# A change to a kernel

A Trainium2 kernel in raw Bass. Each change is traced through the code before it is run; then its result is given, and at the end why.

## The inputs

From the reference program:

~~~python
D_MODEL = 1024
BATCH = 1
SEQ = 512
DEPTH = 1
GRID_W = 64
CTX_LEN = 256
HEAD_DIM = 64
ATT_W = D_MODEL // 2
NA_HEADS = ATT_W // HEAD_DIM
NA_ROWS_MAX = 8
NA_COLS = 16
NA_QCOLS = 16
SG_W = D_MODEL // 4
SG_GROUPS = 4
SG_CHUNK = 128
CV_W = D_MODEL // 4
CV_GROUPS = 4
CV_KERNEL = 31
MIX_W = ATT_W + SG_W + CV_W
N_IN = 3 * ATT_W + 2 * SG_W + 2 * CV_W
D_FF = 256 * ((8 * D_MODEL // 3 + 255) // 256)
FFN_KERNEL = 3
EPS = 1e-6
NEG_INF = -1e30
ATT_HEADS = 8
ATT_WIDTH = ATT_HEADS * HEAD_DIM
CONV_GROUPS = 8
CONV_WIDTH = D_MODEL - ATT_WIDTH
CONV_K = 3
FFN_CONV_K = 3
D_FF_2 = 2816
Q_BLOCK = 128
RMS_EPS = 1e-6
IN_COLS = 3 * ATT_WIDTH + 3 * CONV_WIDTH + 2 * D_MODEL
IN_SPLITS = (ATT_WIDTH, 2 * ATT_WIDTH, 3 * ATT_WIDTH,
             3 * ATT_WIDTH + CONV_WIDTH, 3 * ATT_WIDTH + 2 * CONV_WIDTH,
             3 * ATT_WIDTH + 3 * CONV_WIDTH, 3 * ATT_WIDTH + 3 * CONV_WIDTH + D_MODEL)
_drawn_inputs = setup_inputs
def setup_inputs(seed=0):
    out = dict(first_inputs(seed))
    for name, value in second_inputs(seed + 1).items():
        if name != "x":
            out[name + "_2"] = value
    return out
def setup_inputs(seed=0):
    import zlib
    import numpy as np
    out = dict(_drawn_inputs(seed))
    spreads = {}
    factors = {'norm1_g': 2.992,
     'na_rpb': 4.91,
     'sg_norm_g': 6.116,
     'sg_norm_b': 8.0,
     'sg_b': 3.152,
     'cv_b': 8.0,
     'cv_norm_g': 18.297,
     'cv_norm_b': 40.027,
     'ffn_conv_b': 21.477,
     'norm2_g': 6.006}
    for name, (base, spread) in spreads.items():
        noise = np.random.default_rng([zlib.crc32(name.encode()), seed]).standard_normal(out[name].shape)
        drawn = base * np.exp(spread * noise) if base else spread * noise
        out[name] = __import__('jax').numpy.asarray(drawn.astype(out[name].dtype))
    for name, factor in factors.items():
        out[name] = (out[name] * factor).astype(out[name].dtype)
    return out
~~~

## The kernel

This version passes the check below. Parts that the changes do not touch are left out, as marked.

~~~python
from contextlib import ExitStack
import numpy as np
import concourse.bass as bass
from concourse import mybir
from concourse.alu_op_type import AluOpType as ALU
F32 = mybir.dt.float32
F32R = mybir.dt.float32r
ACT = mybir.ActivationFunctionType
AX = mybir.AxisListType
P = 128
D = 1024
KC = D // P
# ... lines 13 to 40 left out
COLUMN_SIZES = [
    ("ada_b", 6 * KC), ("ada_b4", 4 * KC), ("norm1_g2", 2 * KC), ("norm2_g", KC), ("final_norm_g", KC),
# ... lines 43 to 71 left out
OUT_SPLIT = 5
# ... lines 73 to 80 left out
class Loads:
    def __init__(self, io):
        self.io, self.load, self.tile_load, self.where, self.first, self.n_rows = io, [], [], [], {}, EARLY_ROWS
    def row(self):
        self.load.append(("row", self.io["ada_rows"][self.n_rows, :, :], SLOT, self.n_rows))
        self.n_rows += 1
    def tile(self, group, src, n, k0, count):
        self.first.setdefault(group, len(self.tile_load))
        self.tile_load.append(len(self.load))
        self.where.append((k0, count, n))
        self.load.append(("tile", src, n, len(self.tile_load) - 1))
    def block(self, group, name, o):
        w = self.io[name]
        at = 0
        for n in split_sizes(w.shape[2]):
            self.tile(group, w[o, :, at:at + n, :], n * P, at, n)
            at += n
    def wide(self, group, name, t):
        w = self.io[name]
        self.tile(group, w[t, :, :, :], w.shape[2] * w.shape[3], t * w.shape[2], w.shape[2])
def load_order(io):
    l = Loads(io)
    for t in range(KC // 2):
        l.wide("v", "w_v", t)
    for group, name, o in (
            ("g0", "w_cv", 1), ("a0", "w_cv", 0), ("k0", "w_k", 0), ("q0", "w_q", 0), ("g1", "w_cv", 3), ("a1", "w_cv", 2),
            ("k1", "w_k", 1), ("q1", "w_q", 1), ("v0", "w_sg_v", 0), ("v1", "w_sg_v", 1), ("k2", "w_k", 2), ("q2", "w_q", 2),
            ("u0", "w_sg_u", 0), ("u1", "w_sg_u", 1), ("k3", "w_k", 3), ("q3", "w_q", 3)):
        l.block(group, name, o)
        if "k1" in l.first and group != "k3":
            l.row()
# ... lines 112 to 121 stand in the diff
        l.block("up", "w_ffn_up", f)
        l.block("up", "w_ffn_up", FC + f)
        if l.n_rows < 4 * KC and f >= 2:
            l.row()
    for o in range(KC):
        l.block("down", "w_ffn_down", o)
    for o in range(2 * AC):
        l.block("qk2", "w_qk2", o)
    for t in range(4):
        l.wide("v2", "w_v2", t)
    for kind, *of in BETWEEN:
        if kind == "conv":
            l.block("between", "w_conv3", 3 * of[0] + of[1])
        else:
            l.block("between", "w_gates2", of[0])
    for o in range(KC):
        l.block("merge", "w_gates2", KC + o)
        l.block("merge", "w_att2", o)
        l.block("merge", "w_convb2", o)
    for o in range(KC):
        l.block("out2", "w_out2", o)
# ... lines 143 to 149 left out
def mixer_order(first):
# ... lines 151 to 178 left out
    for o in range(OUT_SPLIT):
# ... lines 180 to 225 left out
def two_blocks(nc, io, out):
    with ExitStack() as whole:
        def sb(stack, name, shape, dt=F32):
            return stack.enter_context(nc.sbuf_tensor(name, shape, dt))
        def semaphore(name):
            return whole.enter_context(nc.semaphore(name))
        x = sb(whole, "x_res", [P, KC, T])
        h_hi = sb(whole, "h_hi", [P, KC, T], F32R)
# ... lines 234 to 237 left out
        mod = sb(whole, "mod", [P, 6 * KC])
        gain = sb(whole, "gain", [P, KC])
        squares = sb(whole, "squares", [P, 2, T])
        normed = sb(whole, "normed", [P, 2, T])
        exact = sb(whole, "exact", [P, 2, T])
# ... lines 243 to 320 left out
        def cols_of(name):
            at, n = COLUMNS[name]
            return cols[:, at:at + n]
# ... lines 324 to 333 left out
        probs, probs_t = (squares, normed), (exact, probs_more)
# ... lines 335 to 344 left out
        loads = load_order(io)
        W = loads.first
        N_TILES = len(loads.tile_load)
# ... lines 348 to 356 left out
        row_load = [i for i, entry in enumerate(loads.load) if entry[0] == "row"]
        MIXER, STEPS = mixer_order(W), stick_order()
        s_c, s_cols, s_consts, s_crow, s_xc, s_sg_small, s_vmid, s_out = (
            semaphore(f"in_{n}") for n in ("c", "cols", "consts", "crow", "xc", "sg_small", "vmid", "out"))
# ... lines 361 to 366 left out
        s_used = semaphore("tile_used")
# ... lines 368 to 382 left out
        class NormSems:
            def __init__(self, at, **others):
                self.square, self.add, self.sum, self.root, self.factor, self.spread = (
                    Count(*of) for of in zip(norm_sems[at], norm_base[at]))
                for i, (n, counted) in enumerate(NORM_COUNTS.items()):
# ... lines 388 to 402 left out
        h_ctx.plain, h_ctx.exact, h_ctx.hi, h_ctx.lo = (Count(semaphore(f"context_{n}"), 0) for n in ("plain", "exact", "hi", "lo"))
        s_factor, s_factor_ctx, s_xn, s_mods, s_gains, s_mod = (
            semaphore(n) for n in ("factor", "factor_ctx", "x_normed", "mods", "gains", "mod"))
        s_cv_gate, s_cv_in, s_tap_v = (semaphore(n) for n in ("cv_gate", "cv_in", "tap_v"))
        s_gelu_v, s_gelu_u, s_sg_turned, s_sg_copied, s_sg_centred, s_sg_root, s_sg_ready, s_sg_mixed, s_sg_done = (
            semaphore(n) for n in ("gelu_v", "gelu_u", "sg_turned", "sg_copied", "sg_centred", "sg_root", "sg_ready",
                                   "sg_mixed", "sg_done"))
        s_k_sum, s_k, s_v_sum, s_v, s_q = (semaphore(n) for n in ("k_sum", "k", "v_sum", "v", "q"))
        s_scores, s_max, s_exp, s_recip, s_probs, s_over, s_copied, s_values = (
            semaphore(n) for n in ("scores", "max", "exp", "recip", "probs", "over", "copied", "values"))
        s_gmean, s_gsquare, s_gcentred, s_groot, s_gfactor, s_gspread, s_gnorm, s_cv_out = (
            semaphore(n) for n in ("g_mean", "g_square", "g_centred", "g_root", "g_factor", "g_spread", "g_norm", "cv_out"))
        s_att, s_mix_hi, s_mix_lo, s_x1, s_late = (semaphore(n) for n in ("att", "mix_hi", "mix_lo", "x1", "late_out"))
        s_up_centre, s_up_conv, s_up_silu, s_up_act, s_a_hi, s_a_lo = (
            semaphore(n) for n in ("up_centre", "up_conv", "up_silu", "up_act", "a_hi", "a_lo"))
        s_x1f, s_x1n, s_down_half = semaphore("x1_ffn"), semaphore("x1_normed"), Count(s_late, OUT_SPLIT + 1)
        s_out2_half = Count(s_late, OUT_SPLIT + 2)
        s_minus, s_qk2, s_v2_sum, s_v2 = (semaphore(n) for n in ("minus", "qk2", "v2_sum", "v2"))
        s_zsum, s_third, s_zabs, s_zexp, s_zln, s_spf, s_sp, s_zall, s_zexpw, s_zval, s_gate_raw = (
            semaphore(f"stick_{n}") for n in ("scores", "third", "abs", "exp", "ln", "softplus", "sp", "sums", "weights", "values", "gate"))
        s_cc, s_ccx, s_cc_centre, s_ccb, s_cnv_hi, s_cnv_lo, s_att_hi, s_att_lo = (
            semaphore(n) for n in ("cc", "ccx", "cc_centre", "ccb", "cnv_hi", "cnv_lo", "att_hi", "att_lo"))
        s_gate_a, s_gate_c, s_ga, s_gc, s_m_sum, s_m_hi, s_m_lo = (
            semaphore(n) for n in ("gate_a", "gate_c", "gated_a", "gated_c", "merged", "m_hi", "m_lo"))
        s_y, s_yn, s_x2_v = (semaphore(n) for n in ("y", "y_normed", "x2_v"))
        s_x1_total, s_cross, s_cross_add, s_x2_total = (semaphore(n) for n in ("x1_total", "cross", "cross_add", "x2_total"))
        s_up2_centre, s_up2_conv, s_up2_gelu, s_up2_act, s_a2_hi, s_a2_lo = (
            Count(sem, FC) for sem in (s_up_centre, s_up_conv, s_up_silu, s_up_act, s_a_hi, s_a_lo))
        s_y2_half, s_last, s_last_sq, s_last_add, s_last_sum, s_last_root, s_last_f, s_last_spread = (
            semaphore(n) for n in ("y2_half", "last", "last_square", "last_add", "last_sum", "last_root", "last_factor",
                                   "last_spread"))
        s_y2, s_yn2, s_x3 = Count(s_y, OUT_UNITS), Count(s_yn, 2 * KC), Count(s_x2_v, 2 * KC)
        STICK_PARTS = (slice(0, 2), slice(2, STICK))
        def stick_place(n, j):
            return {0: (n, 0), 1: (2 + n, 0), 2: (4, n * 2 * P), 3: (2 + n, 3 * P)}[j]
        def stick_columns(n, j, t=None):
            b, at = stick_place(n, j)
            return b, slice(at + ((j if t is None else t) - j) * P, at + (TT - j) * P)
        VALUES_BANK, BETWEEN_BANKS = STICK, NORM_BANKS
# ... lines 442 to 448 stand in the diff
        TAP_PRODUCTS = 124
        PAIRS = [(c, b) for c in range(AC) for b in range(CBLK)]
        def last_two_bank(n, half):
            return 2 * half + n
        def piece(half, k):
            i = KC * half + k
            return normed[:, i // 2 % 2, HALVES[i % 2]]
        OUTPUT_UNITS = [(o, slice(0, T)) for o in range(KC - 3)] + [(o, HALVES[half]) for half in range(2) for o in range(KC - 3, KC)]
        Y_SQUARES, CROSS, SCALED_SQUARES = range(3)
        totals = [exact[:, 0, :], products[:, 0, :], products[:, 1, :]]
        parts_of = [exact[:, 1, :], products[:, 2, :], products[:, 3, :]]
        def added_before(u):
            return sum(1 for v in range(1, u) if OUTPUT_UNITS[v][0] < KC - 1)
        def early_at(i):
            slot = EARLY_SLOTS[i]
            return early[:, slot, :, :], (s_early[slot], 16 * EARLY_SLOTS[:i + 1].count(slot))
        def tensor_program(e):
            freed = {}
            def free(b):
                if b in freed:
                    e.wait_ge(*freed[b])
# ... lines 470 to 476 left out
            def linear_steps(t, n_tiles, b, src_hi, src_lo, ready=None, need=None):
                for i in range(n_tiles):
                    k0, count, _ = loads.where[t + i]
# ... lines 480 to 494 left out
            def side_by_side(t, banks, src_hi, src_lo, ready, need=None):
                parts = [tile_of(t + i) for i in range(2)]
                k0, count, _ = loads.where[t]
# ... lines 498 to 506 left out
            def half_steps(t, b, half, src_hi, src_lo, at=0, order=range(KC), ready=None, need=None, done=None):
                hi, lo = tile_of(t)
                tok = HALVES[half]
                for j, k in enumerate(order):
# ... lines 511 to 578 left out
            def values_high(k, banks, src, ready):
# ... lines 580 to 584 left out
                for n, b in enumerate(banks):
# ... lines 586 to 589 left out
                for n, b in enumerate(banks):
                    e.matmul(bank[b][:, :], src[:, k, n * P:(n + 1) * P], lo[:, w], start=False, stop=False)
            def values_low(k, banks, src, ready):
# ... lines 593 to 595 left out
                for n, b in enumerate(banks):
# ... lines 597 to 625 left out
            norm_sum(n_ctx, k_ctx[:, 0, :], squares[:, 0, 0:CTX], CT)
# ... lines 627 to 672 left out
            def out_product(o, t, j, b, chunks):
                hi, lo = tile_of(t)
                if j == 0:
                    free(b)
                e.wait_ge(s_mix_lo, j + 1)
                k, w = OUT_ORDER[j], slice(j * P, (j + 1) * P)
                done = product(bank[b][:, :], hi[:, w], lo[:, w], h_hi[:, k, :], h_lo[:, k, :], j == 0, j == chunks - 1)
                if j == chunks - 1:
                    done.then_inc(s_used, 1)
            def scores(i):
# ... lines 683 to 688 left out
                for n, part in enumerate((low, high)):
                    e.matmul(bank[n][:, 0:ROWS * SPAN], q_loc[part, c, b * P:(b + 1) * P], k_loc[part, c, span], start=True, stop=True)
                for n, part in enumerate((low, high)):
# ... lines 692 to 703 left out
            def weighted(i):
# ... lines 705 to 713 left out
                for s, v in enumerate(values):
                    for n, part in enumerate((low, high)):
# ... lines 716 to 720 left out
                if b == CBLK - 1:
                    freed[ob] = (s_att, c + 1) if c < 2 else (s_mix_lo, KC - AC + c + 1)
# ... lines 723 to 757 left out
            def group_spread(c, b):
                free(b)
                e.wait_ge(s_gfactor, 1)
                for t in range(TT):
                    for g, part in enumerate((low, high)):
# ... lines 763 to 767 left out
            for kind, *of in MIXER:
                if kind == "scores":
                    scores(*of)
                elif kind == "turn":
                    turn_over(*of)
                elif kind == "values":
                    weighted(*of)
                elif kind == "product":
                    own_product(*of)
                elif kind == "context":
                    context_product(*of)
                elif kind == "sg_turn":
                    gate_turned(*of)
                elif kind == "sg_mix":
                    gate_mixed(*of)
                elif kind == "mean":
                    group_mean(*of)
                elif kind == "group_square":
                    group_squares(of[1])
                elif kind == "group_spread":
                    group_spread(*of)
                elif kind == "out":
                    o, t, j, b, last = of
# ... lines 791 to 806 stand in the diff
                e.wait_ge(*n_two.add.at(KC - 1 + 2 * half))
                sum_over_partitions(b, exact[:, 0, tok], NT, True, True).then_inc(n_two.sum.sem, 1)
            def second_spread(half):
                b, at = NORM_BANKS[half], NT * half
                e.wait_ge(*n_two.factor.at(half + 1))
                spread(b, rstd[:, at:at + NT], NT).then_inc(n_two.spread.sem, 1)
                freed[b] = h_two.plain.at(KC * (half + 1))
            for n, o in enumerate(LAST_TWO):
                half_linear(W["full1"] + n, last_two_bank(n, 0), 0, h_hi, h_lo, order=OUT_ORDER, done=s_late)
                freed[last_two_bank(n, 0)] = (s_x1, 2 * OUT_SPLIT + 2 + n)
            for n, o in enumerate(LAST_TWO):
                steps = half_steps(W["full1"] + n, last_two_bank(n, 1), 1, h_hi, h_lo, order=OUT_ORDER, done=s_used)
                for j, _ in enumerate(steps):
                    if (n, j) == (0, 5):
                        second_sum(0)
                    elif (n, j) == (1, 0):
                        second_spread(0)
                freed[last_two_bank(n, 1)] = (s_x1, 2 * OUT_SPLIT + 4 + n)
            def second_ready(half, k):
                return h_two.lo.chunk(KC * half + k)
            turn = UP_TURN
            tiles, places = [W["up"] + n for n in range(3)], [(turn + n) % 6 for n in range(3)]
# ... lines 829 to 843 left out
            def down_half(half):
                b, tok = (turn + half) % 6, HALVES[half]
                free(b)
                for t in range(W["down"] + 3 * (KC - 1), W["down"] + 3 * KC):
                    k0, count, _ = loads.where[t]
# ... lines 849 to 898 left out
            for i in range(4):
                k0, count, _ = loads.where[W["v2"] + i]
                hi, lo = tile_of(W["v2"] + i)
                for t, b in enumerate(v_banks):
# ... lines 903 to 911 left out
            for t, b in enumerate(v_banks):
# ... lines 913 to 944 left out
            def stick_sums(c):
                every = slice(0, T)
                e.wait_ge(s_sp, 4 * c + 2)
                for b in (0, 1):
                    add_up(b, every, tri, b, every)
                e.wait_ge(s_sp, 4 * c + 4)
                for b in (2, 3, 4):
                    add_up(b, every, tri, b, every)
# ... lines 953 to 960 left out
            def stick_values(c):
# ... lines 962 to 964 left out
                for j in range(TT):
                    for n, part in enumerate((low, high)):
# ... lines 967 to 1019 left out
            def output_spreads(half):
# ... lines 1021 to 1023 left out
                for n, norm in enumerate((n_post, n_four)):
# ... lines 1025 to 1028 left out
            for u in range(KC - 3, OUT_UNITS):
                o, half = (u, 0) if u < KC else (u - 3, 1)
                b = (turn + o) % 6
                for j, _ in enumerate(half_steps(W["out2"] + o, b, half, m_hi, m_lo, done=s_used if half else s_late)):
# ... lines 1033 to 1060 left out
            def last_product(half, i):
                t = W["down2"] + 3 * o + i
                k0, count, _ = loads.where[t]
# ... lines 1064 to 1074 left out
            def last_sums(half):
# ... lines 1076 to 1080 left out
                sum_over_partitions(b, squares[:, half, 0:HALF], NT, False, True).then_inc(s_last_sum, 1)
# ... lines 1082 to 1095 left out
        def scalar_program(e):
            kept = 0
            def prepare(upto):
                nonlocal kept
                for t in range(kept, min(upto, N_TILES)):
                    i, n = loads.tile_load[t], loads.where[t][2]
                    e.wait_ge(s_raw[i % RAW], 16 * (i // RAW + 1))
                    (hi, _), last = kept_at(t)
                    if last >= 0:
                        e.wait_ge(s_used, last + 1)
                    e.activation(hi[:, 0:n], raw[:, i % RAW, 0:n], ACT.Copy).then_inc(s_hi, 1)
                kept = max(kept, upto)
# ... lines 1108 to 1138 left out
            for k in range(KC):
                e.wait_ge(s_x[k // 2], 16)
                square(n_one, k, x[:, k, :], exact[:, 0, :], squares[:, (k - 1) % 2, :])
# ... lines 1142 to 1145 left out
            prepare(1)
            modulated(0)
            modulated(1)
            prepare(2)
            e.wait_ge(s_xc, 16)
            for k in range(KC):
                if k == 5:
                    modulated(2)
                square(n_ctx, k, xc[:, k, :], k_ctx[:, 0, :], squares[:, (k - 1) % 2, 0:CTX])
            modulated(3)
            root(n_ctx, CT)
            prepare(3)
# ... lines 1158 to 1168 left out
            prepare(4)
# ... lines 1170 to 1175 left out
            prepare(W["g0"] + 2)
# ... lines 1177 to 1195 left out
            prepare(W["g0"] + 3)
# ... lines 1197 to 1224 left out
            def after_product(group, t, b):
# ... lines 1226 to 1241 left out
                prepare(t + 4)
# ... lines 1243 to 1255 left out
            for kind, *of in MIXER:
# ... lines 1257 to 1269 left out
                elif kind == "product":
# ... lines 1271 to 1275 left out
                    if (group, last) == ("q3", True):
                        for n, src in enumerate((q_loc[:, 0, :], q_loc[:, 1, :], sg_out[:, 0, :], sg_out[:, 1, :])):
# ... lines 1278 to 1282 left out
                elif kind == "context":
                    group, t, j, b, last = of
                    if last:
                        take_context_keys(int(group[1]), t, b)
                        prepare(t + 4)
# ... lines 1288 to 1296 left out
                elif kind == "group_spread":
                    c, b = of
                    e.wait_ge(s_gnorm, c + 1)
                    e.activation(cv_acc[:, c, :], cv_acc[:, c, :], ACT.Silu, scale=col("cv_norm_g", c),
                                 bias=col("cv_norm_b", c)).then_inc(s_cv_out, 1)
                    e.wait_ge(s_cv_out, c + 1)
                    split_hi(cv_acc[:, c, :], h_hi[:, AC + SC + c, :], s_mix_hi)
                elif kind == "out":
                    o, t, j, b, last = of
                    if last:
                        prepare(t + 4)
            def x1_square(n, count, src, dst):
                e.wait_ge(s_x1, count)
                if n >= 3:
                    e.wait_ge(*n_two.add.at(min(n, KC - 1) - 2))
                e.activation(dst, src, ACT.Square).then_inc(n_two.square.sem, 1)
            def second_root(half):
                at = NT * half
                e.wait_ge(*n_two.sum.at(half + 1))
                e.activation(std[:, at:at + NT], bank[NORM_BANKS[half]][:, 0:NT], ACT.Sqrt, scale=1.0 / D,
                             bias=col("eps")).then_inc(n_two.root.sem, 1)
            def second_hi(half, k):
# ... lines 1319 to 1329 stand in the diff
                x1_square(KC - 2 + n, 2 * OUT_SPLIT + 2 + n, x[:, o, HALVES[0]], squares[:, 1 - n, HALVES[0]])
            second_root(0)
            prepare(W["up"] + 2)
            x1_square(KC, 2 * OUT_SPLIT + 4, x[:, LAST_TWO[0], HALVES[1]], squares[:, 1, HALVES[1]])
            e.wait_ge(s_mod, 2)
            for k in range(3):
                second_hi(0, k)
            x1_square(KC + 1, 2 * OUT_SPLIT + 5, x[:, LAST_TWO[1], HALVES[1]], squares[:, 0, HALVES[1]])
            for k in range(3, 6):
                second_hi(0, k)
            second_root(1)
            e.preload_act_table(ACT.Silu)
            prepare(W["up"] + 3)
            for k in range(6, KC):
                second_hi(0, k)
            for k in range(KC):
                second_hi(1, k)
            for f in range(FC):
                prepare(W["up"] + 2 * f + 4)
                e.wait_ge(s_used, W["up"] + 2 * f + 1)
                if f >= 2:
                    e.wait_ge(s_a_lo, f - 1)
# ... lines 1352 to 1358 left out
                prepare(W["up"] + 2 * f + 5)
            e.preload_act_table(ACT.Sqrt)
            def third_square(half):
# ... lines 1362 to 1364 left out
                e.activation(squares[:, 1, tok], x[:, KC - 1, tok], ACT.Square, scale=both_gains[:, KC - 1:KC]).then_inc(n_three.square.sem, 1)
                e.wait_ge(*n_final.add.at(KC - 2))
                e.activation(squares[:, 0, tok], x[:, KC - 1, tok], ACT.Square).then_inc(n_final.square.sem, 1)
# ... lines 1368 to 1375 left out
            for o in range(KC - 1):
                prepare(min(W["down"] + 3 * o + 5, W["qk2"]))
                if o == 0:
                    e.wait_ge(s_mod, 5)
# ... lines 1380 to 1382 left out
                square(n_final, o, x[:, o, :], exact[:, 0, :], squares[:, 0, :], 1)
                square(n_three, o, x[:, o, :], exact[:, 1, :], squares[:, 1, :], 1, both_gains[:, o:o + 1])
            prepare(W["qk2"])
# ... lines 1386 to 1388 left out
            for k in range(KC):
                third_hi(0, k)
                if k == 1:
                    prepare(W["qk2"] + 1)
                elif k == 2:
                    prepare(W["qk2"] + 2)
                elif k == 3:
                    third_square(1)
                elif k == 4:
                    prepare(W["qk2"] + 3)
# ... lines 1399 to 1408 left out
            for c in range(2 * AC):
                prepare(W["qk2"] + c + 3)
# ... lines 1411 to 1416 left out
            prepare(W["v2"] + 6)
# ... lines 1418 to 1425 left out
            def stick_scores(c):
                for n, part in enumerate(STICK_PARTS):
# ... lines 1428 to 1433 left out
                for n, part in enumerate(STICK_PARTS):
# ... lines 1435 to 1445 left out
            def between(i):
                t, b = W["between"] + i, BETWEEN_BANKS[i % 2]
                kind, c, *n = BETWEEN[i]
                prepare(t + 3)
# ... lines 1450 to 1474 left out
            for o in range(KC):
                t, u, y = W["merge"] + 3 * o, gates[:, o, :], exact[:, o % 2, :]
                prepare(t + 5)
# ... lines 1478 to 1483 left out
                prepare(t + 6)
# ... lines 1485 to 1512 left out
            prepare(W["out2"] + 5)
            for o in range(KC - 3):
                prepare(W["out2"] + (7, 9, 11, 12, 13)[o])
                e.wait_ge(s_used, W["out2"] + o + 1)
                output_unit(o)
            prepare(W["up2"] + UP_HALVES + 1)
# ... lines 1519 to 1543 left out
            for f in range(FC):
                prepare(W["up2"] + ((7, 9)[f] if f < 2 else 2 * f + 4))
                u, y = normed[:, f % 2, :], exact[:, f % 2, :]
                b = [(turn + 2 * f + n) % 6 for n in range(2)]
                for n, (dst, w) in enumerate(((u, 3 * f + 2), (y, 3 * (FC + f) + 2))):
# ... lines 1549 to 1552 left out
                    if n == 0:
                        prepare(W["up2"] + max(2 * f + 4, 8))
# ... lines 1555 to 1560 left out
            for o in range(KC - 1):
                prepare(W["down2"] + 3 * o + 5)
# ... lines 1563 to 1566 left out
                e.activation(squares[:, (o - 1) % 2, :] if o else exact[:, 0, :], b, ACT.Square).then_inc(s_last_sq, 1)
                e.activation(y2_buf[:, o, :], b, ACT.Copy, scale=col("norm_ffn_post_2", o)).then_inc(s_y2.sem, 1)
            prepare(N_TILES)
            turn = (turn + KC - 1) % 6
            for half in range(2):
# ... lines 1572 to 1577 left out
                e.activation(squares[:, half, 0:HALF], b, ACT.Square).then_inc(s_last_sq, 1)
# ... lines 1579 to 1582 left out
        def vector_program(e):
            kept = own = taps = rows_done = 0
            def low(upto):
                nonlocal kept
                for t in range(kept, min(upto, N_TILES)):
                    i, n, (hi, lo) = loads.tile_load[t], loads.where[t][2], kept_at(t)[0]
# ... lines 1589 to 1606 left out
            def row(w):
                nonlocal rows_done
                e.wait_ge(s_silu_row, 1)
                e.tensor_tensor_reduce(out=w, in0=w, in1=silu_row[:, :], scale=1.0, scalar=0.0, op0=ALU.mult, op1=ALU.add,
# ... lines 1611 to 1617 left out
            def rows(before):
                while rows_done < 4 * KC and row_load[rows_done - EARLY_ROWS] < before:
                    i = row_load[rows_done - EARLY_ROWS]
                    e.wait_ge(s_raw[i % RAW], 16 * (i // RAW + 1))
                    row(raw[:, i % RAW, :])
            def modulation_ready(first, count):
                e.wait_ge(s_row, KC * (first + count - 2))
                at = slice(KC * first, KC * (first + count))
                e.tensor_tensor(mod[:, at], mod_raw[:, KC * (first - 2):KC * (first + count - 2)], cols_of("ada_b")[:, at],
                                ALU.add).then_inc(s_mod, 1)
            def tap(n):
                nonlocal taps
                for i in range(taps, min(taps + n, CC * TAPS)):
                    c, k = i // TAPS, i % TAPS
                    src, acc = cv_in[:, c, k:k + T], cv_acc[:, c, :]
                    if k == 0:
                        e.wait_ge(s_cv_in, c + 1)
                        e.wait_ge(s_pads, 2)
                        e.tensor_scalar(acc, src, col("cv_w", i), col("cv_b", c), ALU.mult, ALU.add).then_inc(s_tap_v, 1)
                    else:
                        e.wait_ge(s_tap_v, i)
                        e.scalar_tensor_tensor(out=acc, in0=src, scalar=col("cv_w", i), in1=acc, op0=ALU.mult,
                                               op1=ALU.add).then_inc(s_tap_v, 1)
                taps = min(taps + n, CC * TAPS)
            def before(src, y, w, shift):
                return e.scalar_tensor_tensor(out=y[:, shift:T], in0=src[:, 0:T - shift], scalar=w, in1=y[:, shift:T],
                                              op0=ALU.mult, op1=ALU.add)
            def after_tile(t):
                low(t + 4)
                rows(loads.tile_load[t + 3])
# ... lines 1648 to 1654 left out
            def gains_of(quarter):
# ... lines 1656 to 1658 left out
                e.tensor_tensor(mods[:, k:k + 2, :].rearrange("p k n -> p (k n)"), bank[7][:, 0:8], cols_of("ada_b4")[:, 4 * k:4 * k + 8],
                                ALU.add).then_inc(s_mods, 1)
                e.wait_ge(s_mods, quarter + 1)
                e.scalar_tensor_tensor(out=gains[:, k:k + 2, :], in0=mods[:, k:k + 2, 2:4], scalar=1.0,
                                       in1=cols_of("norm1_g2")[:, 2 * k:2 * k + 4].rearrange("p (k n) -> p k n", n=2), op0=ALU.add,
                                       op1=ALU.mult).then_inc(s_gains, 1)
            def normed_x(k):
                e.wait_ge(s_factor, 1)
                e.tensor_tensor(x_normed(k), x[:, k, :], factor, ALU.mult).then_inc(s_xn, 1)
# ... lines 1668 to 1672 left out
            def normed_context(k):
                e.wait_ge(s_factor_ctx, 1)
                e.tensor_tensor(xc[:, k, :], xc[:, k, :], factor_ctx, ALU.mult).then_inc(h_ctx.plain.sem, 1)
# ... lines 1676 to 1681 left out
            for k in range(1, KC):
                add(n_one, k, exact[:, 0, :], squares[:, (k - 1) % 2, :])
# ... lines 1684 to 1693 left out
            for k in range(1, 3):
                add(n_ctx, k, k_ctx[:, 0, :], squares[:, (k - 1) % 2, 0:CTX])
# ... lines 1696 to 1698 left out
            for k in range(3, 5):
                add(n_ctx, k, k_ctx[:, 0, :], squares[:, (k - 1) % 2, 0:CTX])
            normed_x(4)
            modulated_lo(2)
            for k in range(5, KC - 1):
                add(n_ctx, k, k_ctx[:, 0, :], squares[:, (k - 1) % 2, 0:CTX])
# ... lines 1705 to 1757 left out
            def gated_input(c, t, b):
# ... lines 1759 to 1761 left out
                e.tensor_tensor(rows_of(dst), grid_of(bank[b][:, :]), rows_of(dst), ALU.mult).then_inc(s_cv_in, 1)
            def gate_centred():
                e.wait_ge(s_sg_copied, TT)
                step(e.tensor_scalar(means, sums, 1.0 / SG, None, ALU.mult))
# ... lines 1766 to 1768 left out
            def gate_normed():
# ... lines 1770 to 1772 left out
                for t in range(TT):
                    v = sg_v[:, t, :]
                    then()
                    step(e.scalar_tensor_tensor(out=v, in0=v, scalar=sg_factors[:, t:t + 1], in1=sg_norm_g, op0=ALU.mult, op1=ALU.mult))
                    then()
                    e.tensor_tensor(v, v, sg_norm_b, ALU.add).then_inc(s_sg_ready, 1)
            def gate_mixed(c, b):
# ... lines 1780 to 1784 left out
                e.tensor_tensor(sg_out[:, c, :], bank[b][:, :], sg_out[:, c, :], ALU.mult).then_inc(s_sg_done, 1)
            def mixed_lo(n, src):
                e.wait_ge(s_mix_hi, n + 1)
                e.tensor_tensor(h_lo[:, OUT_ORDER[n], :], src, h_hi[:, OUT_ORDER[n], :].bitcast(F32), ALU.subtract).then_inc(s_mix_lo, 1)
            def attended_lo(i):
                c, b = PAIRS[i]
                if c >= 2 and b == CBLK - 1:
                    e.wait_ge(s_mix_hi, KC - AC + c + 1)
                    e.tensor_tensor(rows_of(h_lo[:, c, :]), grid_of(bank[4 + c % 2][:, :]), rows_of(h_hi[:, c, :].bitcast(F32)),
                                    ALU.subtract).then_inc(s_mix_lo, 1)
            def add_gated(b, o, gate, done, tok=slice(0, T)):
                e.scalar_tensor_tensor(out=x[:, o, tok], in0=bank[b][:, 0:tok.stop - tok.start], scalar=mod[:, gate + o:gate + o + 1],
                                       in1=x[:, o, tok], op0=ALU.mult, op1=ALU.add).then_inc(done, 1)
            after_tile(W["g0"] - 1)
            products = 0
            for kind, *of in MIXER:
# ... lines 1801 to 1809 left out
                elif kind in ("product", "context"):
# ... lines 1811 to 1816 left out
                    if last and (kind == "context" or group[0] != "k"):
                        after_tile(t)
# ... lines 1819 to 1822 left out
                    elif (group, j) == ("q2", 1):
                        modulation_ready(2, 1)
# ... lines 1825 to 1827 left out
                        mixed_lo(2, sg_out[:, 0, :])
                        mixed_lo(3, sg_out[:, 1, :])
                elif kind == "sg_mix":
                    gate_mixed(*of)
                elif kind == "mean":
                    c, b = of
                    e.wait_ge(s_gmean, c + 1)
                    e.tensor_tensor(cv_acc[:, c, :], cv_acc[:, c, :], bank[b][:, :], ALU.subtract).then_inc(s_gcentred, 1)
                elif kind == "group_square":
                    e.wait_ge(s_groot, 1)
                    e.reciprocal(group_factor[:, :], group_std[:, :]).then_inc(s_gfactor, 1)
                elif kind == "group_spread":
                    c, b = of
                    e.wait_ge(s_gspread, c + 1)
                    e.tensor_tensor(cv_acc[:, c, :], cv_acc[:, c, :], bank[b][:, :], ALU.mult).then_inc(s_gnorm, 1)
                elif kind == "out":
                    o, t, j, b, last = of
                    if (o, j) == (0, 1):
                        mixed_lo(4, cv_acc[:, 0, :])
                        mixed_lo(5, cv_acc[:, 1, :])
                    if last:
# ... lines 1849 to 1855 stand in the diff
                    e.wait_ge(*n_two.add.at(n - 1))
                e.tensor_tensor(exact[:, 0, tok], exact[:, 0, tok], squares[:, slot, tok], ALU.add).then_inc(n_two.add.sem, 1)
            def add_last_two(n, half):
                if half:
                    e.wait_ge(s_used, W["full1"] + n + 1)
                else:
                    e.wait_ge(s_late, OUT_SPLIT + n)
                add_gated(last_two_bank(n, half), LAST_TWO[n], 2 * KC, s_x1, HALVES[half])
            def second_factor(half):
                at = NT * half
                e.wait_ge(*n_two.root.at(half + 1))
                e.reciprocal(rstd[:, at:at + NT], std[:, at:at + NT]).then_inc(n_two.factor.sem, 1)
            def second_plain(half, k):
                i = KC * half + k
                if k == 0:
                    e.wait_ge(*n_two.spread.at(half + 1))
                if i >= 4:
                    e.wait_ge(*h_two.lo.at(i - 3))
                e.scalar_tensor_tensor(out=piece(half, k), in0=x[:, k, HALVES[half]], scalar=gain[:, k:k + 1],
                                       in1=bank[NORM_BANKS[half]][:, 0:HALF], op0=ALU.mult, op1=ALU.mult).then_inc(h_two.plain.sem, 1)
            def second_lo(half, k):
                tok = HALVES[half]
                e.wait_ge(*h_two.hi.at(KC * half + k + 1))
# ... lines 1879 to 1887 stand in the diff
                else:
# ... lines 1889 to 1903 stand in the diff
            add_squares(KC - 1, HALVES[0], 0, KC)
            second_factor(0)
            low(W["up"] + 1)
            add_last_two(0, 1)
            low(W["up"] + 2)
            e.wait_ge(s_mod, 3)
            second_plain(0, 0)
            add_squares(KC, HALVES[1], 1, KC + 1)
            for k in range(1, KC):
                second_plain(0, k)
                second_lo(0, k - 1)
                if k == 2:
                    add_last_two(1, 1)
                elif k == 3:
                    add_squares(KC + 1, HALVES[1], 0, KC + 2)
                elif k == 6:
                    second_factor(1)
            low(W["up"] + 3)
            second_lo(0, KC - 1)
            for k in range(KC):
                second_plain(1, k)
# ... lines 1925 to 1928 left out
            for f in range(FC):
# ... lines 1930 to 1933 left out
                e.scalar_tensor_tensor(out=y[:, 0:T - 1], in0=bank[b][:, 1:T], scalar=col("ffn_conv_w", 3 * f + 2),
                                       in1=y[:, 0:T - 1], op0=ALU.mult, op1=ALU.add).then_inc(s_up_conv, 1)
                e.wait_ge(s_up_silu, f + 1)
                e.wait_ge(s_used, W["up"] + 2 * f + 2)
                e.tensor_tensor(y, bank[(b + 1) % 6][:, :], y, ALU.mult).then_inc(s_up_act, 1)
# ... lines 1939 to 1941 left out
                if f < FC - 1:
                    rows(loads.tile_load[W["up"] + 2 * f + 5])
            modulation_ready(5, 1)
            g = cols_of("final_norm_g")
            e.tensor_tensor(both_gains[:, :], g, g, ALU.mult).then_inc(s_mod, 1)
            turn = (UP_TURN + 2 * FC) % 6
            for o in range(KC - 1):
                low(min(W["down"] + 3 * o + 5, W["qk2"]))
                e.wait_ge(s_mod, 4)
                e.wait_ge(s_used, W["down"] + 3 * o + 3)
                add_gated((turn + o) % 6, o, 5 * KC, s_x1f)
                if o >= 2:
                    add(n_final, o - 1, exact[:, 0, :], squares[:, 0, :])
                    add(n_three, o - 1, exact[:, 1, :], squares[:, 1, :])
            turn = (turn + KC - 1) % 6
            def add_third(half):
# ... lines 1958 to 1961 left out
                add_gated((turn + half) % 6, KC - 1, 5 * KC, s_x1f, HALVES[half])
            def add_third_squares(half):
# ... lines 1964 to 1966 left out
                e.tensor_tensor(exact[:, 1, tok], exact[:, 1, tok], squares[:, 1, tok], ALU.add).then_inc(n_three.add.sem, 1)
# ... lines 1968 to 1971 left out
            def third_plain(half, k):
# ... lines 1973 to 1977 left out
                e.scalar_tensor_tensor(out=piece(half, k), in0=x[:, k, HALVES[half]], scalar=gain[:, k:k + 1],
                                       in1=bank[NORM_BANKS[half]][:, 0:HALF], op0=ALU.mult, op1=ALU.mult).then_inc(h_three.plain.sem, 1)
# ... lines 1980 to 1983 left out
            e.tensor_tensor(gain[:, :], cols_of("final_norm_g"), cols_of("norm_mix_pre_2"), ALU.mult).then_inc(s_mod, 1)
            low(W["qk2"])
            add(n_final, KC - 2, exact[:, 0, :], squares[:, 0, :])
            add(n_three, KC - 2, exact[:, 1, :], squares[:, 1, :])
# ... lines 1988 to 1990 left out
            e.wait_ge(s_mod, 6)
# ... lines 1992 to 2013 left out
            e.tensor_tensor(exact[:, 0, :], exact[:, 0, :], squares[:, 0, :], ALU.add).then_inc(n_final.add.sem, 1)
# ... lines 2015 to 2017 left out
            step(e.tensor_tensor(x_total[:, :], rstd[:, n_final.at:n_final.at + TT], std[:, n_three.at:n_three.at + TT], ALU.mult))
            then()
            e.tensor_tensor(x_total[:, :], x_total[:, :], x_total[:, :], ALU.mult).then_inc(s_x1_total, 1)
            low(W["qk2"] + 6)
            e.wait_ge(*n_final.spread.at(1))
            for k in range(KC):
                e.scalar_tensor_tensor(out=x[:, k, :], in0=x[:, k, :], scalar=col("final_norm_g", k), in1=bank[n_final.bank][:, :],
                                       op0=ALU.mult, op1=ALU.mult).then_inc(s_x1n, 1)
# ... lines 2026 to 2030 left out
            def stick_scores(c):
                for n, part in enumerate(STICK_PARTS):
# ... lines 2033 to 2044 left out
            def between(i):
# ... lines 2046 to 2049 left out
                if kind == "conv" and n[0] == 1:
                    e.wait_ge(s_cc, c + 1)
                    e.wait_ge(s_used, t + 1)
                    e.tensor_tensor(u, bank[b][:, :], u, ALU.mult).then_inc(s_ccx, 1)
# ... lines 2054 to 2057 left out
                elif kind == "conv" and n[0] == 2:
                    e.wait_ge(s_used, t + 1)
                    then()
                    e.tensor_tensor(y, bank[b][:, :], y, ALU.mult).then_inc(s_ccb, 1)
# ... lines 2062 to 2072 left out
            for o in range(KC):
# ... lines 2074 to 2077 left out
                e.tensor_tensor(u, bank[(turn + 3 * o + 1) % 6][:, :], u, ALU.mult).then_inc(s_ga, 1)
                e.wait_ge(s_gate_c, o + 1)
                e.wait_ge(s_used, t + 3)
                e.tensor_tensor(y, bank[(turn + 3 * o + 2) % 6][:, :], y, ALU.mult).then_inc(s_gc, 1)
# ... lines 2082 to 2088 left out
            def cross(u):
# ... lines 2090 to 2093 left out
                e.tensor_tensor((parts_of if u else totals)[CROSS][:, tok], x[:, o, tok], y_buf[:, o, tok], ALU.mult).then_inc(s_cross, 1)
# ... lines 2095 to 2110 left out
            def fourth_total(half):
# ... lines 2112 to 2116 left out
                step(e.tensor_tensor(v, sums[:, SCALED_SQUARES * NT:SCALED_SQUARES * NT + NT], f, ALU.mult))
                then()
                step(e.scalar_tensor_tensor(out=v, in0=sums[:, CROSS * NT:CROSS * NT + NT], scalar=2.0, in1=v, op0=ALU.mult, op1=ALU.add))
                then()
                step(e.tensor_tensor(v, v, f, ALU.mult))
                then()
                e.wait_ge(s_x1_total, 1)
                step(e.scalar_tensor_tensor(out=v, in0=v, scalar=1.0 / D, in1=x_total[:, tokens], op0=ALU.mult, op1=ALU.add))
# ... lines 2125 to 2130 left out
            def added_y(half, k):
# ... lines 2132 to 2136 left out
                e.tensor_tensor(y_buf[:, k, tok], y_buf[:, k, tok], bank[NORM_BANKS[half]][:, 0:HALF], ALU.mult).then_inc(s_yn, 1)
                e.wait_ge(s_yn, i + 1)
                e.tensor_tensor(x[:, k, tok], x[:, k, tok], y_buf[:, k, tok], ALU.add).then_inc(s_x2_v, 1)
            def fourth_plain(half, k):
# ... lines 2141 to 2144 left out
                e.scalar_tensor_tensor(out=piece(half, k), in0=x[:, k, HALVES[half]], scalar=col("norm_ffn_pre_2", k),
                                       in1=bank[NORM_BANKS[half]][:, HALF:T], op0=ALU.mult, op1=ALU.mult).then_inc(h_four.plain.sem, 1)
# ... lines 2147 to 2191 left out
            for f in range(FC):
                u, y = normed[:, f % 2, :], exact[:, f % 2, :]
                for n, dst in enumerate((u, y)):
# ... lines 2195 to 2202 left out
                e.tensor_tensor(u, u, y, ALU.mult).then_inc(s_up2_act.sem, 1)
# ... lines 2204 to 2207 left out
            def last_add(k):
# ... lines 2209 to 2211 left out
                e.tensor_tensor(exact[:, 0, :], exact[:, 0, :], squares[:, (k - 1) % 2, :], ALU.add).then_inc(s_last_add, 1)
# ... lines 2213 to 2219 left out
            for half in range(2):
# ... lines 2221 to 2227 left out
                for k in range(0, KC, 2):
                    y, into, i = y2_buf[:, k:k + 2, tok], x[:, k:k + 2, tok], KC // 2 * half + k // 2
                    e.tensor_tensor(y, y, factors, ALU.mult).then_inc(s_yn2.sem, 1)
                    e.wait_ge(*s_yn2.at(i + 1))
                    e.tensor_tensor(into, into, y, ALU.add).then_inc(s_x3.sem, 1)
        def gpsimd_program(e):
            def bias(c):
                e.dma_start(biased[:, c % 2, :, :, :, :, :], io["bias"][c, :, :, :, :, :, :]).then_inc(s_bias[c % 2], 16)
# ... lines 2236 to 2242 left out
            e.dma_start(sg_small[:, :], io["sg_small"]).then_inc(s_sg_small, 16)
# ... lines 2244 to 2246 left out
        def sync_program(e):
            def load(first, beyond):
                for i in range(first, beyond):
                    if i >= RAW:
                        kind, _, _, n = loads.load[i - RAW]
# ... lines 2252 to 2255 left out
                    _, src, n, _ = loads.load[i]
# ... lines 2257 to 2260 left out
            def load_early(first, beyond):
                for i in range(first, beyond):
# ... lines 2263 to 2267 left out
                    if i < ADA_TILES:
                        e.dma_start(tiles, io["ada_turned"][i, :, :, :]).then_inc(there, 16)
                    else:
                        n = 2 * (i - ADA_TILES)
                        e.dma_start(tiles, io["ada_rows"][n:n + 2, :, :].rearrange("t p n -> p t n")).then_inc(there, 16)
            def load_x(i):
                e.dma_start(x[:, 2 * i:2 * i + 2, :], io["x"][:, 2 * i:2 * i + 2, :]).then_inc(s_x[i], 16)
            e.dma_start(silu_c[:, :, :], io["c_cols"]).then_inc(s_c, 16)
            for i in range(KC // 2):
                load_x(i)
            e.dma_start(consts[:, :], io["consts"]).then_inc(s_consts, 16)
            e.dma_start(cols[:, :], io["cols"]).then_inc(s_cols, 16)
# ... lines 2280 to 2283 left out
            e.dma_start(xc[:, :, :], io["ctx"]).then_inc(s_xc, 16)
# ... lines 2285 to 2287 left out
            e.dma_start(silu_row[:, :], io["c_row"]).then_inc(s_crow, 16)
# ... lines 2289 to 2295 left out
            load(6, len(loads.load))
# ... lines 2297 to 2344 left out
def laid_out(i):
# ... lines 2346 to 2348 left out
    small = {
        "ada_b": columns(i["ada_b"][0]),
        "ada_b4": np.repeat(columns(i["ada_b"][0])[:, :2 * KC].reshape(P, 2, KC).transpose(0, 2, 1), 2, axis=2).reshape(P, -1),
        "norm1_g2": np.repeat(columns(i["norm1_g"][0]), 2, axis=1), "norm2_g": columns(i["norm2_g"][0]),
# ... lines 2353 to 2369 left out
    arrays = {
# ... lines 2371 to 2382 left out
        "w_out": w_out, "w_out_last": w_out[:OUT_SPLIT, :, KC - 1, :].transpose(1, 0, 2).reshape(P, -1),
# ... lines 2384 to 2391 left out
def kernel(**inputs):
# ... lines 2393 to 2396 left out
    io = {name: nc.dram_tensor(f"in_{name}", a.shape, mybir.dt.from_np(a.dtype), kind="ExternalInput").ap()
          for name, a in arrays.items()}
    out = nc.dram_tensor("out_x", (P, KC, T), F32, kind="ExternalOutput").ap()
    two_blocks(nc, io, out)
# ... lines 2401 to 2403 left out
~~~

## The check

Each version is built for the chip and then run in the instruction-level simulator with its race detector on. The run must end, and the outputs must be finite and agree with the reference within bounds. A version can fail by a data race, a semaphore race, a deadlock, NaN or inf, wrong values, a read of memory that it has not written, or a refusal by the build. The simulator fills memory that was never written with NaN and refuses most reads of bytes that still belong to an earlier tile.

## Change 1, to the kernel above

~~~diff
--- before.py
+++ after.py
@@ -112,10 +112,10 @@
     for o in range(OUT_SPLIT):
         l.tile("out", io["w_out"][o, :, 0:KC - 1, :], (KC - 1) * P, 0, KC - 1)
         l.row()
+    l.tile("last", io["w_out_last"][:, :], OUT_SPLIT * P, 0, OUT_SPLIT)
     l.block("full0", "w_out", OUT_SPLIT)
     while l.n_rows < ROWS_BEFORE_NORM2:
         l.row()
-    l.tile("last", io["w_out_last"][:, :], OUT_SPLIT * P, 0, OUT_SPLIT)
     for o in range(OUT_SPLIT + 1, KC):
         l.block("full1", "w_out", o)
     for f in range(FC):
@@ -442,7 +442,7 @@
         HALF = T // 2
         HALVES = [slice(0, HALF), slice(HALF, T)]
         NT = TT // 2
-        FINAL_ORDER = (OUT_SPLIT, *range(OUT_SPLIT))
+        FULL_BEFORE_LAST = 4
         ADA_BANKS = (4, 5, 4, NORM_BANKS[0])
         LATE_BANKS = (1, 2, 3, 4, 5)
         LAST_TWO = (OUT_SPLIT + 1, OUT_SPLIT + 2)
@@ -791,16 +791,18 @@
                     out_product(o, t, j, b, KC - 1)
                     if last:
                         freed[b] = (s_x1, o + 1)
-            for j in range(KC):
+            for j in range(FULL_BEFORE_LAST):
                 out_product(OUT_SPLIT, W["full0"], j, 0, KC)
-            freed[0] = (s_x1, OUT_SPLIT + 1)
             for o in range(OUT_SPLIT):
                 hi, lo = tile_of(W["last"])
                 b, w, k = LATE_BANKS[o], slice(o * P, (o + 1) * P), OUT_ORDER[KC - 1]
                 free(b)
                 done = product(bank[b][:, :], hi[:, w], lo[:, w], h_hi[:, k, :], h_lo[:, k, :], True, True)
                 done.then_inc(s_late if o < OUT_SPLIT - 1 else s_used, 1)
-                freed[b] = (s_x1, OUT_SPLIT + 2 + o)
+                freed[b] = (s_x1, OUT_SPLIT + 1 + o)
+            for j in range(FULL_BEFORE_LAST, KC):
+                out_product(OUT_SPLIT, W["full0"], j, 0, KC)
+            freed[0] = (s_x1, 2 * OUT_SPLIT + 1)
             def second_sum(half):
                 b, tok = NORM_BANKS[half], HALVES[half]
                 free(b)
@@ -1319,11 +1321,11 @@
                 e.wait_ge(*h_two.plain.at(KC * half + k + 1))
                 e.activation(h_hi[:, k, HALVES[half]], piece(half, k), ACT.Identity,
                              bias=mod[:, 3 * KC + k:3 * KC + k + 1]).then_inc(h_two.hi.sem, 1)
-            prepare(W["full0"] + 3)
+            prepare(W["last"] + 3)
             e.preload_act_table(ACT.Sqrt)
-            for n, o in enumerate(FINAL_ORDER):
-                x1_square(n, OUT_SPLIT + n + 1, x[:, o, :], squares[:, (n - 1) % 2, :] if n else exact[:, 0, :])
-                if n == 0:
+            for o in range(OUT_SPLIT + 1):
+                x1_square(o, OUT_SPLIT + o + 1, x[:, o, :], squares[:, (o - 1) % 2, :] if o else exact[:, 0, :])
+                if o == 1:
                     prepare(W["full1"] + 2)
             prepare(W["up"] + 1)
             for n, o in enumerate(LAST_TWO):
@@ -1849,7 +1851,10 @@
                         e.wait_ge(s_mod, 1)
                         e.wait_ge(s_used, t + 1)
                         add_gated(b, o, 2 * KC, s_x1)
-                        after_tile(t)
+                        if o < OUT_SPLIT - 1:
+                            after_tile(t)
+                        if o == OUT_SPLIT - 2:
+                            rows(loads.tile_load[W["full1"]])
             def add_squares(n, tok, slot, count):
                 e.wait_ge(*n_two.square.at(count))
                 if n > 1:
@@ -1879,9 +1884,11 @@
                 e.scalar_tensor_tensor(out=h_lo[:, k, tok], in0=piece(half, k), scalar=mod[:, 3 * KC + k:3 * KC + k + 1],
                                        in1=h_hi[:, k, tok].bitcast(F32), op0=ALU.add, op1=ALU.subtract).then_inc(h_two.lo.sem, 1)
             every = slice(0, T)
-            e.wait_ge(s_used, W["full0"] + 1)
-            add_gated(0, OUT_SPLIT, 2 * KC, s_x1, every)
             low(W["full1"] + 1)
+            modulation_ready(3, 2)
+            e.wait_ge(s_mod, 2)
+            e.scalar_tensor_tensor(out=gain[:, :], in0=mod[:, 4 * KC:5 * KC], scalar=1.0, in1=cols_of("norm2_g"), op0=ALU.add,
+                                   op1=ALU.mult).then_inc(s_mod, 1)
             for o in range(OUT_SPLIT):
                 if o < OUT_SPLIT - 1:
                     e.wait_ge(s_late, o + 1)
@@ -1889,15 +1896,14 @@
                     e.wait_ge(s_used, W["last"] + 1)
                 e.wait_ge(s_x1, o + 1)
                 add_gated(LATE_BANKS[o], o, 2 * KC, s_x1, every)
-                if o == 0:
+                if o >= 2:
+                    add_squares(o - 1, every, o % 2, o)
+                if o == 2:
                     low(W["full1"] + 2)
-                else:
-                    add_squares(o, every, (o - 1) % 2, o + 1)
+            add_squares(OUT_SPLIT - 1, every, OUT_SPLIT % 2, OUT_SPLIT)
+            e.wait_ge(s_used, W["full0"] + 1)
+            add_gated(0, OUT_SPLIT, 2 * KC, s_x1, every)
             add_squares(OUT_SPLIT, every, (OUT_SPLIT - 1) % 2, OUT_SPLIT + 1)
-            modulation_ready(3, 2)
-            e.wait_ge(s_mod, 2)
-            e.scalar_tensor_tensor(out=gain[:, :], in0=mod[:, 4 * KC:5 * KC], scalar=1.0, in1=cols_of("norm2_g"), op0=ALU.add,
-                                   op1=ALU.mult).then_inc(s_mod, 1)
             add_last_two(0, 0)
             add_squares(KC - 2, HALVES[0], 1, KC - 1)
             add_last_two(1, 0)
~~~

### Trace

1. The diff by hunk.
   - load_order: tile "last" moves ahead of "full0" and the remaining rows.
   - FINAL_ORDER is replaced by FULL_BEFORE_LAST = 4.
   - Tensor: full0 is split in bank 0 into j = 0..3, then the five "last" products in banks 1..5, then j = 4..7; the freed targets on s_x1 change.
   - Scalar: prepare is renamed to W["last"] + 3; squares run in order 0..5, and a prepare moves to o == 1.
   - Vector, out loop: after_tile is skipped at o = 4, and rows is added at o = 3.
   - Vector, afterwards: modulation_ready(3, 2) and gain come first, then the late adds, with full0's add last.

2. Tile numbering. With W["out"] = u, the old order was full0 = u+5, last = u+6, full1 = u+7. The new order is last = u+5, full0 = u+6, full1 = u+7. s_used is counted in tile order. The tensor queue raises it at out tile 4 (to u+5), at the fifth late product (u+6), and at full0's j = 7 (u+7). Vector waits `W["last"] + 1` = u+6 and `W["full0"] + 1` = u+7. These counts agree, and `prepare(W["last"] + 3)` is still prepare(u+8).

3. s_x1 counts. The out adds give 1..5, late adds 0..4 give 6..10, and full0 gives 11. `freed[b] = (s_x1, OUT_SPLIT + 1 + o)` is 6..10 and `freed[0]` is 11. Scalar's `x1_square(o, OUT_SPLIT + o + 1, ...)` waits 6..11 for chunks 0..5. The next waits, 12 and 13, are `2 * OUT_SPLIT + 2 + n`; these are unchanged and match add_last_two.

4. Could a square slot be overwritten early, or the wrong slot added? Squares 1..5 go to slots 0,1,0,1,0. The adds are: o=2, n=1 slot 0 count 2; o=3, n=2 slot 1 count 3; o=4, n=3 slot 0 count 4; then n=4 slot 1 (5 % 2) count 5; then n=5 slot 0 count 6. Square 3 waits add 1 before rewriting slot 0, square 4 waits add 2, square 5 waits add 3, square 6 waits add 4. Every slot matches its add, so this closes.

5. Does moving modulation_ready(3, 2) starve it? It waits for s_row >= KC*3 = 24. The old o = 4 call, `rows(loads.tile_load[t + 3])`, reached tile u+7 = full1. The new `rows(loads.tile_load[W["full1"]])` at o = 3 reaches the same point. At o = 3, low(u+7) has already covered last and full0, and scalar's prepare(u+7) covers their hi halves, so the row loads behind them are not held by unconverted tiles in printed code. s_mod still goes 2 then 3, and gain waits for 2. No cycle appears here.

6. Could scalar and vector wait on each other around full1's second tile? Vector at o = 2 does add_gated, then add_squares(1) waiting for square count 2, then `low(W["full1"] + 2)`. Scalar after square 1 (s_x1 = 7, already reached) runs `prepare(W["full1"] + 2)`. The hi half needs only an older tile's s_used, and tensor's late products and full0 remainder do not wait for the late adds in printed lines. The slot count is in left-out lines; the order shown is free of a cycle.

7. Does splitting full0's accumulation break it? Chunks j = 0..3 accumulate in bank 0 with start at j = 0. The five intervening products use banks 1..5 with start True. The PSUM page of the Trainium skill says a first_mm clears bits only in the bank and quadrants it writes, so bank 0's partial sum survives, and j = 4..7 add to it.

8. Which wait covers the activations read by the late products? They read `h_hi[:, k, :]` and `h_lo[:, k, :]` with `k = OUT_ORDER[KC - 1]`, the eighth chunk. out_product shows the protocol: `e.wait_ge(s_mix_lo, j + 1)`, so chunk index 7 needs s_mix_lo >= 8. The out tiles run KC-1 chunks, j = 0..6, reaching a wait of 7. In the old code full0 ran j = 0..7 before the late loop, and its j = 7 supplied the wait for 8. The new prefix stops at j = 3, a wait for 4. The wait for 8 now stands after all five late products.

9. Does `free(b)` or `tile_of` replace it? The eighth chunk is written by vector: attended_lo for c = 3, b = CBLK - 1, waits s_mix_hi 8, writes `h_lo[:, 3, :]` and raises s_mix_lo to 8. Tensor sets `freed[ob] = (s_mix_lo, KC - AC + c + 1)`, which is 8 for c = 3, and vector's `bank[4 + c % 2]` puts that in bank 5. If bank 5 still holds that entry, only o = 4 waits for it. Bank 4 carries 7 from c = 2. The scores use banks 0 and 1, so bank 1 for o = 0 would be released by a scores consumer, which precedes the final split. tile_of's body is left out, but its tiles concern weights; last was lowered at after_tile of out tile 2.

10. Could the mixer order imply it anyway? The order of the out steps against the final values step is in left-out lines. If every out step followed the final attended_lo on vector, an s_x1 or lo-tile wait might order the read. The printed structure points the other way: out tiles omit exactly chunk 7, a separate tile carries it, and out_product asks only for 7. Such products are built to run while c = 3 is unfinished. Then late product o = 0 in bank 1 reads h_hi and h_lo chunk 3 with nothing ordering it after the scalar and vector writes.

11. Weighing. Counts, slots, banks and load order close. The unsettled access is the late products' read of chunk `OUT_ORDER[7]`: s_mix_lo is known only to be 7 there. The stale chunk probably holds finite earlier activations, so the race detector should speak before any value check. The forecast is a data race on h_hi/h_lo between the TensorE reads and the last attention split, with the left-out mixer order as the remaining doubt.

Verdict before the run: it fails with a data race (chance of passing: 20 in 100).

### Result

The version failed with a data race.

~~~text
RaceCondition: Single-core race (core 0)
WRITE(h_hi) without proper synchronization with prior op READ(h_hi) which is PE instruction #1203, but this WRITE is only synchronized with PE instructions through #1185.
Prior Instruction I-1835 :  PE Matmult out=[dt.float32@banks_set+1024:[[4096, 128], [1, 512]]] in=[dt.float32r@h_hi_set+1536:[[4096, 128], [1, 512]], dt.float32r@w_hi_set+1152:[[3072, 128], [1, 128]]] start_tensor_calc=False stop_tensor_calc=True tile_size=(128, 128) tile_position=(0, 0)  update:S[late_out]++1
Current Instruction I-8422 : ACT Activation wait:S[values]>=32 out=[dt.float32r@h_hi_set+1536:[[4096, 128], [1, 512]]] in=[dt.float32@banks_set+2560:[[4096, 128], [8, 8], [64, 8], [1, 8]], 0, 1, 0] func=ActivationFunctionType.Copy  update:S[mix_hi]++1
~~~

## Trying a fix

Step 8 found it: PE #1203, which updates `late_out`, is a late product reading `h_hi` at +1536, chunk 3, while the Activation that updates `mix_hi` still has to write it. The late products need `s_mix_lo` at KC before they start.

~~~diff
--- before.py
+++ after.py
@@ -794,4 +794,5 @@
             for j in range(FULL_BEFORE_LAST):
                 out_product(OUT_SPLIT, W["full0"], j, 0, KC)
+            e.wait_ge(s_mix_lo, KC)
             for o in range(OUT_SPLIT):
                 hi, lo = tile_of(W["last"])
~~~

Waiting for eight `s_mix_lo` increments puts the last `h_hi` and `h_lo` chunk writes before all five late products. Those increments come from inside the mixer loops, whose tensor work is already queued, so no cycle should arise, and the later wait at j = 7 becomes redundant. The count of 8 is the one the old order reached. The remaining risk is a hidden fault in the moved row loads or tile slots, which rest partly on left-out lines. Chance of passing: 86 in 100.

The patched version passed the check.

The run confirms that the added wait closes the race and that no second fault shows in the simulator; the patched version was not run on a chip. The patch cures the fault. All five late products read the eighth chunk, so none is held longer than its data requires, and `full0` j = 0..3 still run ahead of it. Nothing of the change is undone.

## Why change 1 failed

The rule comes from the code: a PE read of activation chunk `OUT_ORDER[j]` needs `s_mix_lo` at j + 1, as `e.wait_ge(s_mix_lo, j + 1)` in `out_product` states. Before the change the late products needed no wait of their own, because `full0` ran j = 0..7 ahead of them on the same queue. The hazard also holds on a chip: the engines synchronise only through semaphores, per the Trainium skill's architecture page, so PE can multiply stale data (not run).

The trace in hindsight. The forecast was right. Steps 8 and 10 decided it, and they hold. Two sentences are too narrow, without effect on the forecast: step 6's "needs only an older tile's s_used" leaves out the wait on `s_raw` in `prepare`, and step 9's "written by vector" covers only the lo part, since the message shows ScalarE writing the hi part.

Step 9's release of bank 1 "by a scores consumer" and step 10's mixer order rested on left-out lines. The result settles the doubt over the order: PE's read came before the last split's write, which it should have followed, and nothing ordered the two. The message names `h_hi` and late product o = 1, whose output is in bank 2; step 10's o = 0 and `h_lo` are not named. Since the patched version differs from the failing one only in the wait, its pass agrees with steps 2 to 7, though no run tested each hunk alone.

To carry over. When an accumulation is split and other products move into the gap, check which operand each moved product reads and whether the wait that covered it was issued only by the part now left behind.
